# A change to a kernel

A Trainium2 kernel in raw Bass. Each change is traced through the code before it is run; then its result is given, and at the end why.

## The inputs

From the reference program:

~~~python
D_MODEL = 1024
BATCH = 1
SEQ = 512
DEPTH = 1
D_MIX = D_MODEL
HEAD_DIM = 64
ATTN_WIDTH = D_MIX // 2
CONV_WIDTH = D_MIX - ATTN_WIDTH
N_HEADS = ATTN_WIDTH // HEAD_DIM
N_KV_HEADS = 2
GQA_GROUP = N_HEADS // N_KV_HEADS
KV_WIDTH = N_KV_HEADS * HEAD_DIM
N_CONV_GROUPS = CONV_WIDTH // HEAD_DIM
WINDOW = 128
CONV_K = 3
IN_WIDTH = ATTN_WIDTH + 2 * KV_WIDTH + 3 * CONV_WIDTH
N_KEYS = 128
N_EXPERTS = N_KEYS * N_KEYS
PEER_HEADS = 8
PEER_TOPK = 16
D_KEY = 256
D_HALF = D_KEY // 2
PEER_CHUNK = 128
EPS = 1e-6
NEG = -1e30
DEPTH_2 = 2
N_MIXERS = 2
MLA_HEADS = 8
MLA_Q_LORA = 256
MLA_KV_LORA = 256
MLA_NOPE = 128
MLA_ROPE = 64
MLA_V = 128
ROPE_THETA = 10000.0
Q_BLOCK = 128
HGRN_HEADS = 8
HGRN_DK = D_MODEL // HGRN_HEADS
HGRN_DV = D_MODEL // HGRN_HEADS
HGRN_CHUNK = 64
D_FF = ((8 * D_MODEL // 3 + 255) // 256) * 256
D_PLE = 256
LN_EPS = 1e-5
RMS_EPS = 1e-6
DEEPNORM_ALPHA = (2 * DEPTH_2) ** 0.25
DEEPNORM_BETA = (8 * DEPTH_2) ** -0.25
_drawn_inputs = setup_inputs
def setup_inputs(seed=0):
    out = dict(first_inputs(seed))
    for name, value in second_inputs(seed + 1).items():
        if name != "x":
            out[name + "_2"] = value
    return out
def setup_inputs(seed=0):
    import zlib
    import numpy as np
    out = dict(_drawn_inputs(seed))
    spreads = {}
    factors = {'norm1_g': 3.454,
     'b_in': 3.007,
     'attn_sinks': 8.0,
     'attn_out_g': 5.021,
     'conv_out_g': 5.349,
     'b_out': 4.044,
     'norm2_g': 4.016,
     'final_g': 3.237,
     'mla_q_norm_2': 8.0,
     'mla_kv_norm_2': 8.0,
     'hgrn_lb_logits_2': 8.0,
     'hgrn_out_norm_2': 5.839}
    for name, (base, spread) in spreads.items():
        noise = np.random.default_rng([zlib.crc32(name.encode()), seed]).standard_normal(out[name].shape)
        drawn = base * np.exp(spread * noise) if base else spread * noise
        out[name] = __import__('jax').numpy.asarray(drawn.astype(out[name].dtype))
    for name, factor in factors.items():
        out[name] = (out[name] * factor).astype(out[name].dtype)
    return out
~~~

## The kernel

This version passes the check below. Parts that the changes do not touch are left out, as marked.

~~~python
import numpy as np
import concourse.bass as bass
from concourse import mybir
from contextlib import ExitStack
F32 = mybir.dt.float32
F32R = mybir.dt.float32r
U32 = mybir.dt.uint32
I32 = mybir.dt.int32
ALU = mybir.AluOpType
ACT = mybir.ActivationFunctionType
AX = mybir.AxisListType.X
PLANES = 74
P = 128
T = 512
D = 1024
KC = D // P
TB = T // P
RING = 4
SPLIT = 2
# ... lines 20 to 24 left out
EARLY = 18
# ... lines 26 to 45 left out
    for tb in ROUTES[1:]:
# ... lines 47 to 56 left out
ROW_PLANES = (48, 54, 58, 8, 12, 32, 36, 40)
# ... lines 58 to 60 left out
def place_rows():
# ... lines 62 to 65 left out
    while slot < down - 1:
# ... lines 67 to 73 left out
        add = dot + (1 if dot < down else 2)
# ... lines 75 to 86 left out
ROWS_AT = place_rows()
# ... lines 88 to 108 left out
FIRST = {}
# ... lines 110 to 114 left out
PRODUCTS += [("dqkv", 6), ("uv", 8), ("qk", 24), ("w_o", 8), ("ffn_in0", 2 * FF), ("ffn_down0", 8),
             ("ple_proj0", 8), ("ple_gate0", 8), ("hgrn", 32), ("hgrn_o", 8), ("ffn_in1", 2 * FF),
             ("ffn_down1", 8), ("ple_proj1", 8), ("ple_gate1", 8)]
PROD = {}
_p = 0
for _name, _n in PRODUCTS:
    PROD[_name] = _p
    _p += _n
# ... lines 123 to 128 stand in the diff
for _name, _n in NORMS:
    NSQ[_name] = _s0
    _s0 += _n
SPLITS = [("norm1", 8), ("mix", 8), ("norm2", 8), ("x_mla", 8), ("ckv", 2), ("cq", 2), ("o_mla", 8), ("mix0", 8),
          ("ff0", FF), ("p0", 2), ("ffn0", 8), ("x_hgrn", 8), ("o_hgrn", 8), ("mix1", 8), ("ff1", FF), ("p1", 2),
          ("ffn1", 8)]
# ... lines 135 to 156 left out
def build(nc, stream, ada_w, x_in, params, positions, expert_rows, ple_in, out, gate_map, gelu_map):
    with ExitStack() as ctx:
        def sb(name, shape, dt=F32):
            return ctx.enter_context(nc.sbuf_tensor(name, shape, dt))
        def sem(name):
            return ctx.enter_context(nc.semaphore(name))
        ps = ctx.enter_context(nc.psum_tensor("ps", [P, 8, T], F32))
# ... lines 164 to 166 left out
        X = sb("X", [P, KC, T])
# ... lines 168 to 175 left out
        A = sb("A", [P, PLANES, T])
# ... lines 177 to 179 left out
        ones = sb("ones", [P, P])
        pick_halves = sb("pick_halves", [P, 28 + P])
        pick_block = sb("pick_block", [P, P + 96])
# ... lines 183 to 190 left out
        early_root = sb("early_root", [P, len(NORMS) + 1])
# ... lines 192 to 214 left out
        sq_ready = sem("sq_ready")
        sq_used = sem("sq_used")
        root_ready = sem("root_ready")
# ... lines 218 to 220 left out
        scaled_ready = sem("scaled_ready")
        h_ready = sem("h_ready")
# ... lines 223 to 231 stand in the diff
        scores_ready = sem("scores_ready")
        shift_ready = sem("shift_ready")
# ... lines 234 to 303 left out
        def col(name, j=0, n=1):
            return par[:, COL[name] + j:COL[name] + j + n]
        def plane(i):
            return A[:, i, :]
# ... lines 308 to 310 left out
            def do(self, ins):
                ins.then_inc(self.sem, 1)
                self.n += 1
                return self.n
            def wait(self, n=None):
                self.eng.wait_ge(self.sem, self.n if n is None else n)
# ... lines 317 to 319 left out
        ADA_FIRST, ADA_RING, ADA_LAST, ADA_END, ADA_SUMS = 24, 44, 52, 32, (60, 62, 16, 18, 20, 22)
# ... lines 321 to 323 left out
        def ada_planes(g):
            first = ADA_FIRST + 8 * g if g < 4 else ADA_RING + 8 * (g % 2) if g < 8 else ADA_LAST if g < 11 else ADA_END
# ... lines 326 to 355 left out
        FIGURES = 52
        index = A[:, FIGURES, 0:P].bitcast(U32)
# ... lines 358 to 361 left out
        DOWN_BANKS, TURNED_BANKS = (2, 6, 0), (2, 3, 0, 1, 4, 5, 6, 7)
        SUM_PLANES = (62, 24, 26, 28)
        POS_AT, ROPE_AT, ROPE_STEPS, ROPE_EVERY, SIN_AT = 2, 8, 12, 4, 60
        def row_buffer(n):
            first = ROW_PLANES[ROWS_AT[n][1]]
# ... lines 367 to 373 stand in the diff
        SLOTS = 8
        def two(first, h):
            return plane(first + h % 2)
        def out_gate(h):
            return plane((HGT, HGT + 1, HVF + 1)[h % 3])
        def states(h, c):
            first = HSTATE + 2 * (h % 2) + c // 4
# ... lines 381 to 385 left out
        NORM = {}
        NORM.update(norm1=(68, 72), heads=(68, 16), norm2=(68, 72), final=(68, 72),
                    cq=(68, 72), ckv=(68, 73), mix0=(68, 72), ffn0=(68, 72), mix1=(68, 72),
                    ffn1=(68, 72))
        AFTER = {"mix0": "mla", "ffn0": "ffn0", "mix1": "hgrn", "ffn1": "ffn1"}
        eps_col = {1e-6: eps[:, 0:1], 1e-5: eps[:, 1:2]}
        def sm(unit, c, n=1):
# ... lines 393 to 398 stand in the diff
        BLOCKED = ("norm1", "norm2", "final", "ckv", "cq", "mix0", "ffn0", "mix1", "ffn1")
        def by_tb(ap):
            return ap.rearrange("p (b t) -> p b t", b=TB)
        def blocked_rstd(name):
            at = P if name == "cq" else 0
            return ps[:, 4:8, at:at + P]
        RELEASED = ("w_in", "w_out", "w_query", "dqkv", "ffn_in0", "ple_gate0", "ffn_in1", "ple_gate1")
# ... lines 406 to 412 stand in the diff
                return "ckv", KN + 4 * (t // 3) + j
            pair = (0, 0, 1, 2, 0, 3)[t]
# ... lines 415 to 439 left out
        def _(pe):
            mm = nc.tensor.matmul
# ... lines 442 to 450 left out
            def three(out_, left, right, start, stop):
                (lh, ll), (rh, rl) = left, right
                first = mm(out_, lh, rh, start=start, stop=False)
# ... lines 454 to 483 left out
            def linear(name, operand, kb=8, tiles=None, first=0, count=None, mean_of=None, begun=False,
                       fill=lambda: None, ready=None, whole=lambda k: X[:, k, :]):
                t0 = FIRST[tiles or name]
                p0 = p_first = PROD[name] + first
                pad = 8 * -(-kb // 8) if kb > 8 else kb
                n = dict(PRODUCTS)[name] if count is None else count
                body = max(SPLIT, 2 * pad // 8)
                per = body * 8 // pad
                def some(t0, p0, i, np_, released=False, first=True):
                    for q in range(np_):
                        p = p0 + q
                        if q == 0 and released:
                            if first:
                                unsplit(name, ready, whole)
                            continue
                        pe.wait_ge(bank_free, i * per + p + 1)
                        for b in range(kb):
                            s, w = divmod(q * pad + b, 8)
                            if w == 0:
                                tile_in(t0 + s, i * body)
                            wh, wl = (x[(t0 + s) % SPLIT][:, w, :] for x in (whi, wlo))
                            if p == p_first + released:
                                pe.wait_ge(lo_ready, SPL[operand] + b + 1)
                            begun, last = three(ps[:, p % 2, :], (wh, wl), (hi(operand, b), lo(operand, b)), b == 0,
                                                b == kb - 1)
                            if w == 0:
                                begun.then_inc(tiles_started, 1)
                        last.then_inc(product_ready, 1)
                loops = n // per
# ... lines 513 to 526 stand in the diff
                        some(t0, p0, 0, per, released=True, first=not begun)
                    with pe.Fori(int(name in RELEASED), loops) as i:
                        some(t0, p0, i, per)
                    if n > loops * per:
                        some(t0 + loops * body, p0 + loops * per, 0, n - loops * per)
                else:
                    some(t0, p0, 0, n)
            def release(last):
                pe.wait_ge(product_ready, last)
                pe.sem_inc(tiles_started, 1)
# ... lines 537 to 547 stand in the diff
                if g >= 2:
                    pe.wait_ge(root_ready, g - 1)
# ... lines 550 to 560 stand in the diff
                for i in range(i0, i1):
                    c, j = NSQ["heads"] + i, HEADS_ORDER[i]
                    pe.wait_ge(sq_ready, c + 1)
                    mm(ps[:, 7, :], pick_halves[:, 28 - 4 * j:28 + P - 4 * j], plane(NORM["heads"][0] + c % 4),
                       start=i == 0, stop=i == KC - 1).then_inc(sq_used, 1)
            def spread(j):
                pe.wait_ge(rstd_ready, NUMBER["heads"] + 1)
                if j >= 4:
                    pe.wait_ge(scaled_ready, SCALED["heads"] + j - 3)
                mm(ps[:, 4 + j % 4, :], spread_halves[:, j, :], plane(NORM["heads"][1]), start=True, stop=True)\
# ... lines 571 to 576 stand in the diff
                        .then_inc(rstd_spread, 1)
            def ada_columns(part):
# ... lines 579 to 588 left out
            def ada_direct(part):
                bank, tiles = ada_bank(part), ada_planes(2 * part + 1)
# ... lines 591 to 919 left out
            for m in range(16):
# ... lines 921 to 935 left out
                for g in range(2):
                    for kb in range(n + 1):
                        last = mm(ps[:, 6, g * P:(g + 1) * P], A[:, VM + 2 * pair + g, kb * P:(kb + 1) * P],
                                  A[:, MPT[m % 2] + g, kb * P:(kb + 1) * P], start=kb == 0, stop=kb == n)
                last.then_inc(o_ready, 1)
            out_part("w_o", "o_mla", 0, 6, 8, 0)
# ... lines 942 to 948 stand in the diff
                    p, t = PROD[f"ple_proj{i}"] + q, FIRST[f"ple_proj{i}"] + q // 4
                    if q % 4 == 0:
                        tile_in(t)
                    pe.wait_ge(bank_free, p + 1)
                    for b in range(2):
                        wh, wl = (x[t % SPLIT][:, q % 4 * 2 + b, :] for x in (whi, wlo))
                        if q == 0:
                            pe.wait_ge(lo_ready, SPL[f"p{i}"] + b + 1)
                        begun, last = three(ps[:, p % 2, :], (wh, wl), (hi(f"p{i}", b), lo(f"p{i}", b)), b == 0, b == 1)
                        if q % 4 == 0 and b == 0:
                            begun.then_inc(tiles_started, 1)
                    last.then_inc(product_ready, 1)
            def ffn_and_ple(i):
                spread_rstd(f"mix{i}")
# ... lines 963 to 970 stand in the diff
                linear(f"ple_gate{i}", f"ffn{i}", ready=lambda k: pe.wait_ge(h_ready, KC * LN[f"ffn{i}"] + k + 1))
            ffn_and_ple(0)
            def hgrn_part(h, part, k0, k1):
                t, p = FIRST["hgrn"] + 4 * h + part, PROD["hgrn"] + 4 * h + part
# ... lines 975 to 987 left out
            def hgrn_first(k0, k1):
                unsplit("hgrn", lambda k: pe.wait_ge(residual_ready, RES["ple0"] + k + 1), lambda k: X[:, k, :], k0, k1)
# ... lines 990 to 1007 left out
            def hgrn_deltas(h):
                if h:
                    pe.wait_ge(state_ready, (NCH - 1) * h)
                for c in range(NCH - 1):
# ... lines 1012 to 1014 left out
                    ins = mm(ps[:, 3 + 2 * odd, w], A[r, HKT, w], A[r, HV + h % 2, w], start=True, stop=True)
# ... lines 1016 to 1050 left out
            for i in range(HEADS + 2):
                a, b, c = i, i - 1, i - 2
                for s in range(SLOTS):
# ... lines 1054 to 1065 left out
                    if c >= 0:
                        if s == 0:
                            hgrn_out(c)
                        if s == 2:
# ... lines 1070 to 1072 left out
                            mm(ps[:, 2, :], ones[:], plane(HSQ), start=True, stop=True).then_inc(hsum_ready, 1)
                    if 0 <= b < HEADS:
# ... lines 1075 to 1079 left out
                        if s == 1:
                            pe.wait_ge(bank_free, 2 + PROD["hgrn"] + 4 * b + VALUE + 1)
# ... lines 1082 to 1084 left out
                            pe.wait_ge(vt_taken, b + 1)
                            hgrn_deltas(b)
                        if s >= 1:
# ... lines 1088 to 1094 stand in the diff
        def _(act):
            fn = nc.scalar.activation
            def take(name, j, out_, func=ACT.Copy, **kw):
                p = PROD[name] + j
                act.wait_ge(product_ready, p + 1)
                fn(out_, ps[:, p % 2, :], func, **kw).then_inc(bank_free, 1)
            def norm(name, src, ready, width, eps):
                squares(name, src, ready)
                root(name, width, eps)
            def squares(name, src, ready):
# ... lines 1105 to 1107 left out
                for j in range(k):
                    c = NSQ[name] + j
                    if c >= 4:
                        act.wait_ge(sq_used, c - 3)
                    ready(j)
                    fn(plane(NORM[name][0] + c % 4), src(j), ACT.Square).then_inc(sq_ready, 1)
            def root(name, width, eps):
                k = SUMMED[name]
                g = NUMBER[name]
                act.wait_ge(sq_used, NSQ[name] + k)
                if name in BLOCKED:
                    fn(A[:, NORM[name][1], 0:P], ps[:, 2 + g % 2, 0:P], ACT.Sqrt, scale=1.0 / width,
                       bias=eps_col[eps]).then_inc(root_ready, 1)
                else:
                    fn(plane(NORM[name][1]), ps[:, 7, :], ACT.Sqrt, scale=1.0 / width, bias=eps_col[eps])\
                        .then_inc(root_ready, 1)
            def high(name, src, ready, func=ACT.Copy, **kw):
                for j in range(dict(SPLITS)[name]):
                    ready(j)
                    fn(hi(name, j), src(j), func, **{k: x(j) for k, x in kw.items()}).then_inc(hi_ready, 1)
# ... lines 1128 to 1162 left out
            def win_exps(u):
# ... lines 1164 to 1170 left out
                for g in range(4):
                    last = fn(pv[:, g, lo:2 * P], ps[:, 2 + g // 2, (g % 2) * 256 + lo:(g % 2) * 256 + 256], ACT.Exp,
                              bias=sm(u, g), accum_out=sm(u, 12 + g))
# ... lines 1174 to 1368 left out
            for b in range(TB):
# ... lines 1370 to 1373 left out
                bank = DOWN_BANKS[b - 1] if b else 4
# ... lines 1375 to 1393 left out
            def take_values(name, at, first):
                for j in range(2 * TB):
                    act.wait_ge(product_ready, PROD[name] + at + j + 1)
                    fn(A[:, first + 4 * (j % 2):first + 4 * (j % 2) + 4, j // 2 * P:j // 2 * P + P],
                       ps[:, j, :].rearrange("p (h e) -> p h e", h=4), ACT.Copy).then_inc(bank_free, 1)
# ... lines 1399 to 1403 left out
            scale = 192 ** -0.5
            def mla_exps(m):
# ... lines 1406 to 1409 left out
                for g in range(2):
                    last = fn(A[:, MPROBS[m % 2] + g, 0:(n + 1) * P], ps[:, 2 + g, 0:(n + 1) * P], ACT.Exp,
                              bias=sm(m, g), scale=scale, accum_out=sm(m, 12 + g))
                last.then_inc(exp_ready, 1)
            def mla_turned(m):
                w = (mla_unit(m)[0] + 1) * P
                fn(A[:, MPT[m % 2]:MPT[m % 2] + 2, 0:w], ps[:, 4:6, 0:w], ACT.Copy).then_inc(pt_taken, 1)
            def mla_out(m):
                n, pair = mla_unit(m)
                fn(A[:, OM + 2 * pair:OM + 2 * pair + 2, n * P:(n + 1) * P],
                   ps[:, 6, 0:2 * P].rearrange("p (c t) -> p c t", c=2), ACT.Copy).then_inc(o_taken, 1)
            def high_pair(pair):
                act.wait_ge(o_taken, UNITS + 4 * pair + 4)
                for j in range(2 * pair, 2 * pair + 2):
                    fn(hi("o_mla", j), plane(OM + j), ACT.Copy).then_inc(hi_ready, 1)
# ... lines 1425 to 1429 left out
            def mla_first():
                for i in range(PAIR_PRODUCTS, PAIR_PRODUCTS + 2):
# ... lines 1432 to 1442 stand in the diff
                    scaled(j)
                    act.wait_ge(scaled_ready, SCALED[name] + j + 1)
# ... lines 1445 to 1453 stand in the diff
                        act.wait_ge(product_ready, i * 4 + p + 1)
                        fn(plane(SG + j), ps[:, p % 2, :], ACT.Silu).then_inc(bank_free, 1)
                        act.wait_ge(product_ready, i * 4 + p + 2)
                        fn(plane(UU + j), ps[:, (p + 1) % 2, :], ACT.Copy).then_inc(bank_free, 1)
                        act.wait_ge(ff_ready, i * 2 + FF * f + j + 1)
# ... lines 1459 to 1470 stand in the diff
                    if j < KC:
                        take(f"ple_gate{f}", j, plane(TMPG + j), ACT.Sigmoid)
                    if f == 0 and j:
                        act.wait_ge(residual_ready, RES["ple0"] + j)
                        fn(hi("x_hgrn", j - 1), X[:, j - 1, :], ACT.Copy).then_inc(hi_ready, 1)
            ffn_and_ple(0)
            for i in range(HEADS + 3):
                a, b, c, d = i, i - 1, i - 2, i - 3
                if 0 <= b < HEADS:
# ... lines 1480 to 1482 left out
                    act.wait_ge(bank_free, 2 + PROD["hgrn"] + 4 * b + OUT_GATE + 1)
# ... lines 1484 to 1487 left out
                    fn(plane(HKT), ps[:, 2, :], ACT.Copy).then_inc(kt_taken, 1)
                if 0 <= c < HEADS:
# ... lines 1490 to 1497 left out
                    fn(plane(HSQ), ps[:, 4, :], ACT.Square).then_inc(hsq_ready, 1)
                    act.sem_inc(intra_taken, 1)
                if 0 <= b < HEADS:
# ... lines 1501 to 1503 left out
                    fn(two(HV, b), ps[:, 2, :], ACT.Copy).then_inc(vt_taken, 1)
                if 0 <= d < HEADS:
                    act.wait_ge(gated_ready, d + 1)
                    fn(hi("o_hgrn", d), two(HO, d), ACT.Copy).then_inc(hi_ready, 1)
                if a < HEADS:
# ... lines 1509 to 1514 left out
                    fn(two(HK, a), ps[:, p % 2, :], ACT.Sigmoid, scale=-1.0).then_inc(bank_free, 1)
                if 0 <= c < HEADS:
# ... lines 1517 to 1519 left out
                    fn(plane(HRS), ps[:, 2, :], ACT.Sqrt, scale=1.0 / P, bias=eps_col[1e-6]).then_inc(hroot_ready, 1)
                if a < HEADS:
# ... lines 1522 to 1532 left out
                    for lv in range(LEVELS):
                        e = a * LEVELS + lv
                        act.wait_ge(gap_ready, e + 1)
                        x = plane(HE + e % (2 * LEVELS))
                        fn(x, x, ACT.Exp).then_inc(gap_exp, 1)
                        if lv == 2:
# ... lines 1539 to 1546 stand in the diff
            v = nc.vector
            own = Steps(dve, dve_step)
            def taken(name, j):
                dve.wait_ge(bank_free, 2 + PROD[name] + j + 1)
            def inverse(name):
                dve.wait_ge(root_ready, NUMBER[name] + 1)
                r = A[:, NORM[name][1], 0:P] if name in BLOCKED else plane(NORM[name][1])
                v.reciprocal(r, r).then_inc(rstd_ready, 1)
            def scaled(name, j, src, gain, dst):
# ... lines 1556 to 1561 stand in the diff
                else:
                    rstd = plane(NORM[name][1])
                    dve.wait_ge(rstd_ready, NUMBER[name] + 1)
                v.scalar_tensor_tensor(out=dst, in0=src, scalar=gain, in1=rstd, op0=ALU.mult, op1=ALU.mult)\
                    .then_inc(scaled_ready, 1)
            def low(name, j, src, shift=None):
                dve.wait_ge(hi_ready, SPL[name] + j + 1)
                h = hi(name, j).bitcast(F32)
                if shift is None:
                    ins = v.tensor_tensor(lo(name, j), src, h, ALU.subtract)
                else:
                    ins = v.scalar_tensor_tensor(out=lo(name, j), in0=src, scalar=shift, in1=h, op0=ALU.add,
                                                 op1=ALU.subtract)
                ins.then_inc(lo_ready, 1)
# ... lines 1576 to 1591 left out
            t0, t1, t2 = small[:, 32:40], small[:, 40:48], small[:, 48:56]
# ... lines 1593 to 1610 left out
            def ada_accumulate(g, k0=0, k1=4):
                part, half = divmod(g, 2)
                tiles = ada_planes(g)
                total = ada_partial(part)
# ... lines 1615 to 1618 left out
                for k in range(k0, k1):
# ... lines 1620 to 1623 left out
                    if c == 0:
                        ins = v.tensor_scalar(total, tiles[:, k, :], cs[:, c:c + 1], None, ALU.mult)
                    else:
                        ins = v.scalar_tensor_tensor(out=total, in0=tiles[:, k, :], scalar=cs[:, c:c + 1], in1=total,
# ... lines 1628 to 1997 left out
            scale = 192 ** -0.5
            def mla_shift(m):
# ... lines 2000 to 2006 left out
                v.tensor_scalar(sm(m, 0, 2), sm(m, 0, 2), -scale, None, ALU.mult).then_inc(shift_ready, 1)
# ... lines 2008 to 2024 left out
                if m in ROTATING:
                    rotate(ROTATING[m])
# ... lines 2027 to 2061 stand in the diff
                layer_norm(f"mix{f}", "ln_mix_g", "ln_mix_b")
                ff_hi, ff_lo = parts[f"ff{f}"]
                with dve.Fori(0, FF // 2) as i:
                    for j in range(2):
                        dve.wait_ge(bank_free, i * 4 + 2 + PROD[f"ffn_in{f}"] + 2 * j + 2)
                        v.tensor_tensor(gated[:, j, :], plane(SG + j), plane(UU + j), ALU.mult).then_inc(ff_ready, 1)
# ... lines 2068 to 2073 left out
                dve.wait_ge(h_ready, KC * LN[f"mix{f}"] + KC)
                residual(f"ffn_down{f}", TMPD, f"ffn{f}")
                layer_norm(f"ffn{f}", "ln_ffn_g", "ln_ffn_b")
                dve.wait_ge(h_ready, KC * LN[f"ffn{f}"] + KC)
                def add_ple(j):
# ... lines 2079 to 2081 left out
                    v.tensor_tensor(X[:, j, :], X[:, j, :], plane(TMPP + j), ALU.add).then_inc(residual_ready, 1)
# ... lines 2083 to 2126 left out
            def keep_pairs(h, lv):
# ... lines 2128 to 2131 left out
                if lv == 0:
                    if h >= 2:
                        dve.wait_ge(intra_ready, h - 1)
                    ins = v.tensor_tensor(kept, pairs, mask.unsqueeze(1).broadcast_to([P, TB, P]), ALU.mult)
                else:
                    dve.wait_ge(masked_ready, u)
                    ins = v.copy_predicated(kept, mask.bitcast(U32).unsqueeze(1).broadcast_to([P, TB, P]), pairs)
# ... lines 2139 to 2204 left out
        def _(pool):
# ... lines 2206 to 2227 left out
            def split(slot, n, i=0, held=True):
# ... lines 2229 to 2233 left out
                g.tensor_scalar(h[:], raw[:], 1.0, 0.0, ALU.mult, ALU.add).then_inc(whi_ready, 1)
                pool.wait_ge(whi_ready, i * RING + n + 1)
                g.tensor_tensor(rest[:], raw[:], h[:].bitcast(F32), ALU.subtract).then_inc(split_ready, 1)
            def loaded(n):
                pool.wait_ge(weights_loaded[n % RING], 16 * (n // RING + 1))
# ... lines 2239 to 2244 stand in the diff
                    with pool.Fori(0, loops) as i:
                        for n in range(n0, n0 + RING):
                            split(n % RING, n, i)
                for n in range(n0 + loops * RING, n1):
# ... lines 2249 to 2282 left out
            done = 3
            for name in UNSPLIT[1:]:
# ... lines 2285 to 2287 left out
                if name == "dqkv":
                    begun = tile_at(ROWS_AT[0][GATHER]) + 1
                    split_tiles(done, FIRST["up"] + begun)
                    for t in range(begun, NKEY + 2):
                        split((FIRST["up"] + t) % RING, FIRST["up"] + t)
                        for slot in range(UP_SLOTS):
                            if tile_at(slot) + 1 == t:
                                for row in rows_at(slot, GATHER):
                                    gather(row)
                    for m in range(NKEY):
                        if m + 2 < NKEY:
                            low_weights(FIRST["down"] + m + 2)
                        for row in rows_at(UP_SLOTS + m, GATHER):
                            gather(row)
# ... lines 2302 to 2309 stand in the diff
                if name == "dqkv":
                    for j in (0, 2, 4):
                        pool.wait_ge(sq_ready, NSQ["final"] + j + 2)
                        total, other = (plane(NORM["final"][0] + (NSQ["final"] + j + k) % 4) for k in range(2))
                        g.tensor_tensor(total, total, other, ALU.add).then_inc(pairs_added, 1)
# ... lines 2315 to 2335 left out
            done = FIRST["hgrn_o"] + 2
            for name in ("ffn_in1", "ple_gate1"):
# ... lines 2338 to 2344 stand in the diff
        @block.sync
        def _(sp):
# ... lines 2347 to 2352 left out
            sp.dma_start(X[:], x_in).then_inc(x_loaded, 16)
# ... lines 2354 to 2365 left out
            def refills(n0, n1):
                loops = (n1 - n0) // RING
# ... lines 2368 to 2397 left out
            done = FIRST["keys"] + RING + 2
            for name in UNSPLIT[3:]:
                refills(done, FIRST[name] + RING)
                refill_unsplit(name)
                done = FIRST[name] + RING + 1
# ... lines 2403 to 2492 left out
~~~

## The check

Each version is built for the chip and then run in the instruction-level simulator with its race detector on. The run must end, and the outputs must be finite and agree with the reference within bounds. A version can fail by a data race, a semaphore race, a deadlock, NaN or inf, wrong values, a read of memory that it has not written, or a refusal by the build. The simulator fills memory that was never written with NaN and refuses most reads of bytes that still belong to an earlier tile. The race detector takes semaphore waits and drains, with what follows from them, as order. Queue order serves between TensorE's matmuls and transposes, except in the row-tile case below; on another engine it does not order a compute instruction's write after an earlier compute instruction's read, whatever the distance. It also counts as data races, when nothing orders them, two engines on one PSUM bank and 32-partition quadrant, reads included; two matmuls from different row tiles of one tiling mode into one bank and quadrant; and two Pool instructions in which different Q7 cores both read or both write the same 16 partitions, the cores being counted from each operand's start partition. A wait on an engine's compute instruction covers its earlier compute instructions. Most reads of SBUF or PSUM bytes last written under another tensor's name are refused, padding included.

## Change 1, to the kernel above

~~~diff
--- before.py
+++ after.py
@@ -123,6 +123,7 @@
 NORMS = [("norm1", KC), ("heads", KC), ("norm2", KC), ("final", KC), ("ckv", 2), ("cq", 2), ("mix0", KC), ("ffn0", KC),
          ("mix1", KC), ("ffn1", KC)]
 SUMMED = dict(NORMS)
+FIRST_MEAN = 5
 NUMBER = {_name: _i for _i, (_name, _) in enumerate(NORMS)}
 NSQ = {}
 _s0 = 0
@@ -223,9 +224,19 @@
         residual_ready = sem("residual_ready")
         mean_ready = sem("mean_ready")
         total_ready = sem("total_ready")
-        squares_added = sem("squares_added")
+        deviations_ready = sem("deviations_ready")
+        late_ready = sem("late_ready")
+        ln_squares = sem("ln_squares")
+        ln_added = sem("ln_added")
+        ln_summed = sem("ln_summed")
+        shift_sums = sem("shift_sums")
+        shift_taken = sem("shift_taken")
+        shift_spread = sem("shift_spread")
+        shift_copied = sem("shift_copied")
+        recentered = sem("recentered")
+        pool_recentered = sem("pool_recentered")
+        variance_ready = sem("variance_ready")
         pairs_added = sem("pairs_added")
-        centered_ready = sem("centered_ready")
         shifted_ready = sem("shifted_ready")
         v_turned = sem("v_turned")
         v_taken = sem("v_taken")
@@ -367,7 +378,7 @@
             return A[:, first:first + 4, :].rearrange("p a t -> p (a t)")
         DOWN, COS, SIN, ANG, POS, CQN, CKN, QN, QR, QS, KN, VM, OM = 16, 64, 65, 66, 62, 27, 29, 40, 48, 52, 56, 0, 8
         MPROBS, MPT = (16, 18), (68, 70)
-        TMPO, CENTER, SG, UU, TMPD, TMPG, TMPP, PRAW = 40, 56, 16, 18, 0, 40, 48, 66
+        TMPO, SG, UU, TMPD, TMPG, TMPP, PRAW = 40, 16, 18, 0, 40, 48, 66
         HQ, HLF, HK, HVF, HG, HKH, HKT, HV, HGT, HE, HM, HMASK = 16, 18, 20, 22, 24, 26, 27, 28, 30, 32, 44, 46
         HSTATE, HO, HSQ, HRS = 48, 52, 54, 55
         FORGET, VALUE, OUT_GATE, QUERY = range(4)
@@ -393,6 +404,16 @@
             return small[:, 64 + 16 * (unit % 2) + c:64 + 16 * (unit % 2) + c + n]
         TOTAL, SQUARES = 72, 73
         LN = {"mix0": 0, "ffn0": 1, "mix1": 2, "ffn1": 3}
+        OF_RESIDUAL = {"mla": "mix0", "ffn0": "ffn0", "hgrn": "mix1", "ffn1": "ffn1"}
+        CENTER = {"mix0": 56, "ffn0": 8, "mix1": 24, "ffn1": 8}
+        SQ_PLANES = {"mix0": 68, "ffn0": 68, "mix1": 16, "ffn1": 68}
+        LATE = {"mix0": 30, "ffn0": 66, "mix1": 20, "ffn1": 66}
+        SHIFT = 64
+        RECENTERED, ON_POOL = (0, 1, 2, 4, 6), (3, 5, 7)
+        shift_rows, shift_square, variance = (A[:, TOTAL, a * P:(a + 1) * P] for a in (1, 2, 3))
+        shift_all = ps[:, 4:8, P:2 * P]
+        def ln_square(name, j):
+            return plane(SQ_PLANES[name] + j % 4) if j else plane(SQUARES)
         spread_halves = A[:, PQ:PQ + 2, :].rearrange("p a (j m) -> p (a j) m", m=P)
         SCALED = NSQ
         PACKED = {"heads": pick_halves}
@@ -406,7 +427,6 @@
         UNSPLIT = ("w_in", "w_out", "w_query", "dqkv", "ffn_in0", "ple_gate0", "hgrn", "ffn_in1", "ple_gate1")
         RES = {"w_out": 0, "peer": 8, "mla": 16, "ffn0": 24, "ple0": 32, "hgrn": 40, "ffn1": 48, "ple1": 56}
         WIN_ORDER = (0, 2, 1, 3)
-        RESIDUALS = ("mla", "ffn0", "hgrn", "ffn1")
         def qk_product(i):
             t, j = divmod(i, 4)
             if t % 3 == 1:
@@ -513,14 +533,11 @@
                 if mean_of:
                     if not begun:
                         some(t0, p0, 0, per)
-                    with pe.Fori(1, loops) as i:
+                    with pe.Fori(1, loops - 1) as i:
                         some(t0, p0, i, per)
-                    pe.wait_ge(total_ready, 1 + list(RESIDUALS).index(mean_of))
-                    mm(ps[:, 4, :], ones[:], plane(TOTAL), start=True, stop=False)
-                    pe.wait_ge(residual_ready, RES[mean_of] + KC)
-                    mm(ps[:, 4, :], ones[:], X[:, KC - 1, :], start=False, stop=True).then_inc(mean_ready, 1)
-                    if mean_of in ("mla", "hgrn"):
-                        busy(3, 2)
+                    pe.wait_ge(total_ready, 1 + LN[OF_RESIDUAL[mean_of]])
+                    mm(ps[:, 4, :], ones[:], plane(TOTAL), start=True, stop=True).then_inc(mean_ready, 1)
+                    some(t0 + (loops - 1) * body, p0 + (loops - 1) * per, 0, per)
                     fill()
                 elif loops > 1:
                     if name in RELEASED:
@@ -537,11 +554,27 @@
             def busy(bank, n):
                 for _ in range(n):
                     mm(ps[:, bank, P:T], ident[:], scan_keep[:, P:T], start=True, stop=True)
-            def block_sums(name, src, first, last):
+            def block_sums(name, src, first, last, bank=None):
                 for tb in range(TB):
-                    done = mm(ps[:, 2 + NUMBER[name] % 2, 0:P], pick_block[:, 96 - 32 * tb:96 + P - 32 * tb],
+                    done = mm(ps[:, bank or 2 + NUMBER[name] % 2, 0:P], pick_block[:, 96 - 32 * tb:96 + P - 32 * tb],
                               src[:, tb * P:(tb + 1) * P], start=first and tb == 0, stop=last and tb == TB - 1)
                 return done
+            def ln_sums(name):
+                i = LN[name]
+                pe.wait_ge(ln_added, (KC - 2) * (i + 1))
+                block_sums(name, plane(SQUARES), True, False)
+                pe.wait_ge(late_ready, i + 1)
+                block_sums(name, plane(LATE[name]), True, False, bank=5)
+                pe.wait_ge(deviations_ready, KC * (i + 1))
+                block_sums(name, plane(CENTER[name] + KC - 1), False, True, bank=5).then_inc(shift_sums, 1)
+                pe.wait_ge(ln_squares, KC * (i + 1))
+                block_sums(name, ln_square(name, KC - 1), False, True).then_inc(ln_summed, 1)
+            def spread_shift(name):
+                pe.wait_ge(shift_taken, LN[name] + 1)
+                for tb in range(TB):
+                    row = slice(32 * tb, 32 * tb + 1)
+                    mm(shift_all[:, tb, :], ones[row, :], shift_rows[row, :], start=True, stop=True)\
+                        .then_inc(shift_spread, 1)
             def sums(name):
                 k = SUMMED[name]
                 g = NUMBER[name]
@@ -550,11 +583,6 @@
                 for j in range(k):
                     c = NSQ[name] + j
                     squares = plane(NORM[name][0] + c % 4)
-                    if name in LN and j >= 4:
-                        if j % 2 == 0:
-                            pe.wait_ge(squares_added, 2 * LN[name] + j // 2 - 1)
-                            block_sums(name, squares, False, j == k - 2).then_inc(sq_used, 2)
-                        continue
                     pe.wait_ge(sq_ready, c + 1)
                     block_sums(name, squares, j == 0, j == k - 1).then_inc(sq_used, 1)
             def head_sums(i0, i1):
@@ -571,6 +599,8 @@
                     .then_inc(spread_ready, 1)
             def spread_rstd(name):
                 pe.wait_ge(rstd_ready, NUMBER[name] + 1)
+                if name in LN:
+                    pe.wait_ge(shift_copied, LN[name] + 1)
                 for tb in range(TB):
                     row = slice(32 * tb, 32 * tb + 1)
                     mm(blocked_rstd(name)[:, tb, :], ones[row, :], A[row, NORM[name][1], 0:P], start=True, stop=True)\
@@ -942,7 +972,8 @@
             out_part("w_o", "o_mla", 1, 4, 8, 4)
             linear("w_o", "o_mla", mean_of="mla", begun=True)
             release(PROD["w_o"] + 8)
-            sums("mix0")
+            ln_sums("mix0")
+            spread_shift("mix0")
             busy(3, 2)
             def ple_products(i, q0, q1):
                 for q in range(q0, q1):
@@ -963,8 +994,10 @@
                 busy(3, 2)
                 linear(f"ffn_in{i}", f"mix{i}", ready=lambda k: pe.wait_ge(h_ready, KC * LN[f"mix{i}"] + k + 1))
                 linear(f"ffn_down{i}", f"ff{i}", kb=FF, mean_of=f"ffn{i}", fill=lambda: ple_products(i, 0, 1))
-                sums(f"ffn{i}")
-                ple_products(i, 1, 3)
+                ln_sums(f"ffn{i}")
+                ple_products(i, 1, 2)
+                spread_shift(f"ffn{i}")
+                ple_products(i, 2, 3)
                 spread_rstd(f"ffn{i}")
                 ple_products(i, 3, 8)
                 release(PROD[f"ple_proj{i}"] + 8)
@@ -1088,7 +1121,8 @@
                             hgrn_pairs(b, s - 1)
             linear("hgrn_o", "o_hgrn", mean_of="hgrn", begun=True)
             release(PROD["hgrn_o"] + 8)
-            sums("mix1")
+            ln_sums("mix1")
+            spread_shift("mix1")
             busy(3, 2)
             ffn_and_ple(1)
         @block.scalar
@@ -1432,11 +1466,32 @@
                     take_qk(i)
             attention(UNITS, 16, mla_exps, mla_turned, mla_out, mla_extra, mla_first)
             high_pair(3)
-            for j in range(KC):
-                take("w_o", j, plane(TMPO + j))
+            def take_residual(stage, tmp, name, fill=lambda: None):
+                i, g = LN[name], NUMBER[name]
+                def square(j):
+                    if j > 4:
+                        act.wait_ge(ln_added, (KC - 2) * i + j - 4)
+                    act.wait_ge(deviations_ready, KC * i + j + 1)
+                    fn(ln_square(name, j), plane(CENTER[name] + j), ACT.Square).then_inc(ln_squares, 1)
+                for j in range(KC):
+                    take(stage, j, plane(tmp + j))
+                    if j == FIRST_MEAN:
+                        fn(early_root[:, g:g + 1], ones[:, 0:1], ACT.Sqrt)
+                        for m in range(FIRST_MEAN):
+                            square(m)
+                    if j == KC - 2:
+                        for m in range(FIRST_MEAN, KC - 1):
+                            square(m)
+                fill()
+                square(KC - 1)
+            take_residual("w_o", TMPO, "mix0")
             def layer_norm(name, g, b, rooted=lambda: None, scaled=lambda j: None):
                 i = LN[name]
-                norm(name, lambda j: plane(CENTER + j), lambda j: act.wait_ge(centered_ready, KC * i + j + 1), D, 1e-5)
+                act.wait_ge(variance_ready, i + 1)
+                fn(A[:, NORM[name][1], 0:P], variance, ACT.Sqrt, scale=1.0 / D, bias=eps_col[1e-5]).then_inc(root_ready, 1)
+                act.wait_ge(recentered, len(RECENTERED) * i + 1)
+                fn(plane(SHIFT).rearrange("p (b t) -> p b t", b=TB), shift_all, ACT.Copy, scale=-1.0 / D)\
+                    .then_inc(shift_copied, 1)
                 rooted()
                 bias = [col(b, KC * int(name[-1]) + j) for j in range(KC)]
                 for j in range(KC):
@@ -1445,9 +1500,8 @@
                     fn(X[:, j, :], X[:, j, :], ACT.Identity, bias=bias[j]).then_inc(h_ready, 1)
                 high(name, lambda j: X[:, j, :], lambda j: act.wait_ge(h_ready, KC * i + j + 1))
             def ffn_and_ple(f):
-                act.wait_ge(residual_ready, RES[AFTER[f"mix{f}"]] + KC)
+                layer_norm(f"mix{f}", "ln_mix_g", "ln_mix_b")
                 act.dma_start(A[:, PRAW:PRAW + 2, :], ple_in[f]).then_inc(p_loaded, 16)
-                layer_norm(f"mix{f}", "ln_mix_g", "ln_mix_b")
                 with act.Fori(0, FF // 2) as i:
                     for j in range(2):
                         p = PROD[f"ffn_in{f}"] + 2 * j
@@ -1459,12 +1513,10 @@
                         fn(parts[f"ff{f}"][0][:, bass.ds(i * 2 + j, 1), :], gated[:, j:j + 1, :], ACT.Copy)\
                             .then_inc(hi_ready, 1)
                 high(f"p{f}", lambda j: plane(PRAW + j), lambda j: act.wait_ge(p_loaded, 16 * (f + 1)))
-                for j in range(KC):
-                    take(f"ffn_down{f}", j, plane(TMPD + j))
                 def take_ple(j0, j1):
                     for j in range(j0, j1):
                         take(f"ple_proj{f}", j, plane(TMPP + j))
-                take_ple(0, 1)
+                take_residual(f"ffn_down{f}", TMPD, f"ffn{f}", lambda: take_ple(0, 1))
                 layer_norm(f"ffn{f}", "ln_ffn_g", "ln_ffn_b", lambda: take_ple(1, 3),
                            lambda j: take_ple(2 + j, 3 + j) if j in (1, 2, 3, 4, 5) else None)
                 for j in range(KC + 1):
@@ -1539,8 +1591,7 @@
                             if a >= 3:
                                 act.wait_ge(gated_ready, a - 2)
                             take("hgrn", 4 * a + OUT_GATE, out_gate(a))
-            for j in range(KC):
-                take("hgrn_o", j, plane(TMPO + j))
+            take_residual("hgrn_o", TMPO, "mix1")
             ffn_and_ple(1)
         @block.vector
         def _(dve):
@@ -1556,6 +1607,10 @@
                 if name in BLOCKED:
                     rstd, src, dst = blocked_rstd(name), by_tb(src), by_tb(dst)
                     dve.wait_ge(rstd_spread, TB * (BLOCKED.index(name) + 1))
+                    if name in LN and j in ON_POOL:
+                        dve.wait_ge(pool_recentered, len(ON_POOL) * LN[name] + ON_POOL.index(j) + 1)
+                    elif name in LN:
+                        dve.wait_ge(recentered, len(RECENTERED) * LN[name] + RECENTERED.index(j) + 1)
                 elif name in PACKED:
                     rstd = ps[:, 4 + j % 4, :]
                     dve.wait_ge(spread_ready, KC * list(PACKED).index(name) + j + 1)
@@ -2027,35 +2082,81 @@
             for j in range(6, KC):
                 low("o_mla", j, plane(OM + j))
             def residual(stage, tmp, to):
-                total = plane(TOTAL)
+                name = OF_RESIDUAL[to]
+                i = LN[name]
+                total, squares = plane(TOTAL), plane(SQUARES)
+                def deviation(j):
+                    dve.wait_ge(mean_ready, i + 1)
+                    dve.wait_ge(residual_ready, RES[to] + j + 1)
+                    v.scalar_tensor_tensor(out=plane(CENTER[name] + j), in0=ps[:, 4, :], scalar=-1.0 / (P * FIRST_MEAN),
+                                           in1=X[:, j, :], op0=ALU.mult, op1=ALU.add).then_inc(deviations_ready, 1)
+                def add_square(j):
+                    dve.wait_ge(ln_squares, KC * i + j + 1)
+                    if j > 1:
+                        dve.wait_ge(ln_added, (KC - 2) * i + j - 1)
+                    v.tensor_tensor(squares, squares, ln_square(name, j), ALU.add).then_inc(ln_added, 1)
                 for j in range(KC):
                     taken(stage, j)
                     v.scalar_tensor_tensor(out=X[:, j, :], in0=X[:, j, :], scalar=ALPHA, in1=plane(tmp + j),
                                            op0=ALU.mult, op1=ALU.add).then_inc(residual_ready, 1)
-                    if 1 <= j < KC - 1:
+                    if 1 <= j < FIRST_MEAN:
                         dve.wait_ge(residual_ready, RES[to] + j + 1)
                         own.wait()
                         ins = v.tensor_tensor(total, X[:, 0, :] if j == 1 else total, X[:, j, :], ALU.add)
-                        if j < KC - 2:
+                        if j < FIRST_MEAN - 1:
                             own.do(ins)
                         else:
                             ins.then_inc(total_ready, 1)
+                    if j == FIRST_MEAN:
+                        for m in range(FIRST_MEAN + 1):
+                            deviation(m)
+                        for m in range(1, 4):
+                            add_square(m)
+                    elif j > FIRST_MEAN:
+                        deviation(j)
+                    if j == KC - 2:
+                        for m in range(4, KC - 1):
+                            add_square(m)
+                        dve.wait_ge(deviations_ready, KC * i + KC - 1)
+                        v.tensor_tensor(plane(LATE[name]), plane(CENTER[name] + FIRST_MEAN),
+                                        plane(CENTER[name] + FIRST_MEAN + 1), ALU.add).then_inc(late_ready, 1)
             def layer_norm(name, gain, bias):
                 i = LN[name]
-                dve.wait_ge(mean_ready, i + 1)
-                dve.wait_ge(residual_ready, RES[AFTER[name]] + KC)
-                for j in range(KC):
-                    v.scalar_tensor_tensor(out=plane(CENTER + j), in0=ps[:, 4, :], scalar=-1.0 / D, in1=X[:, j, :],
-                                           op0=ALU.mult, op1=ALU.add).then_inc(centered_ready, 1)
-                for j in (4, 6):
-                    c = NSQ[name] + j
-                    dve.wait_ge(sq_ready, c + 2)
-                    total = plane(NORM[name][0] + c % 4)
-                    v.tensor_tensor(total, total, plane(NORM[name][0] + c % 4 + 1), ALU.add).then_inc(squares_added, 1)
+                dve.wait_ge(shift_sums, i + 1)
+                v.tensor_copy(shift_rows, ps[:, 5, 0:P]).then_inc(shift_taken, 1)
+                dve.wait_ge(shift_taken, i + 1)
+                own.do(v.scalar_tensor_tensor(out=shift_square, in0=shift_rows, scalar=-1.0 / D, in1=shift_rows,
+                                              op0=ALU.mult, op1=ALU.mult))
+                own.wait()
+                dve.wait_ge(ln_summed, i + 1)
+                v.tensor_tensor(variance, shift_square, ps[:, 2 + NUMBER[name] % 2, 0:P], ALU.add)\
+                    .then_inc(variance_ready, 1)
+                def recenter(j):
+                    dve.wait_ge(deviations_ready, KC * i + j + 1)
+                    c = plane(CENTER[name] + j)
+                    if j == 0:
+                        dve.wait_ge(shift_spread, TB * (i + 1))
+                        ins = v.scalar_tensor_tensor(out=by_tb(c), in0=shift_all, scalar=-1.0 / D, in1=by_tb(c),
+                                                     op0=ALU.mult, op1=ALU.add)
+                    else:
+                        dve.wait_ge(shift_copied, i + 1)
+                        ins = v.tensor_tensor(c, c, plane(SHIFT), ALU.add)
+                    ins.then_inc(recentered, 1)
+                def scale(j):
+                    scaled(name, j, plane(CENTER[name] + j), col(gain, KC * int(name[-1]) + j), X[:, j, :])
+                recenter(0)
                 inverse(name)
-                dve.wait_ge(centered_ready, KC * (i + 1))
-                for j in range(KC):
-                    scaled(name, j, plane(CENTER + j), col(gain, KC * int(name[-1]) + j), X[:, j, :])
+                recenter(1)
+                scale(0)
+                recenter(2)
+                scale(1)
+                scale(2)
+                recenter(4)
+                scale(3)
+                scale(4)
+                recenter(6)
+                for j in range(5, KC):
+                    scale(j)
                 for j in range(KC):
                     low(name, j, X[:, j, :])
             def ffn_and_ple(f):
@@ -2239,6 +2340,13 @@
                 pool.wait_ge(split_ready, n)
                 pool.sem_inc(whi_ready, 1)
                 pool.sem_inc(split_ready, 1)
+            def recenter(name):
+                i = LN[name]
+                pool.wait_ge(shift_copied, i + 1)
+                for j in ON_POOL:
+                    pool.wait_ge(deviations_ready, KC * i + j + 1)
+                    c = plane(CENTER[name] + j)
+                    g.tensor_tensor(c, c, plane(SHIFT), ALU.add).then_inc(pool_recentered, 1)
             def split_tiles(n0, n1):
                 loops = (n1 - n0) // RING
                 if loops:
@@ -2302,8 +2410,12 @@
                 else:
                     split_tiles(done, n)
                 loaded(n)
+                if name == "ple_gate0":
+                    recenter("ffn0")
                 split((n + 1) % RING, n + 1)
                 done = n + 2
+                if name == "ffn_in0":
+                    recenter("mix0")
                 if name != "hgrn":
                     split((n + 2) % RING, n + 2, held=False)
                     done = n + 3
@@ -2338,7 +2450,11 @@
                 n = FIRST[name]
                 split_tiles(done, n)
                 loaded(n)
+                if name == "ple_gate1":
+                    recenter("ffn1")
                 split((n + 1) % RING, n + 1)
+                if name == "ffn_in1":
+                    recenter("mix1")
                 split((n + 2) % RING, n + 2, held=False)
                 done = n + 3
             split_tiles(done, NTILES)
~~~

### Trace

1. Hunks in order.
- FIRST_MEAN=5 is added.
- New semaphores replace squares_added and centered_ready.
- CENTER becomes a table, joined by SQ_PLANES, LATE, SHIFT=64, RECENTERED, ON_POOL. Three slices of plane 72 and shift_all (banks 4-7, columns 128:256) are named.
- linear's mean moves before the last loop trip.
- ln_sums (bank 2 or 3, plus bank 5) and spread_shift are added; sums loses its LN branch; spread_rstd gains a wait.
- ACT gets take_residual and a new layer_norm; the PRAW DMA moves after layer_norm.
- DVE gets a new residual and layer_norm, and scaled gets waits.
- Pool recenters j=3,5,7.

2. Algebra. The mean is that of planes 0-4: scalar -1/(128*5), with `total` accumulated for j=1..4 and plane 0 folded in at j=1. The deviations of planes 0-4 therefore sum to zero per token, so S = d5+d6+d7. `late` holds d5+d6, and ln_sums adds CENTER+7. The variance sum is Σd² - S²/D, and shift_square = (S·-1/D)·S. Recentering adds -S/D. ACT takes sqrt with scale 1/D. All of this agrees with a layer norm.

3. PE loop. For w_o, kb=8, body=2, per=2, loops=4. For ffn_down, FF=22, pad=24, body=6, per=2, loops=4. The head trip does products 0,1; `Fori(1, loops - 1)` does i=1,2, products 2-5; the tail `some(t0 + 3*body, p0 + 6, 0, per)` does 6,7. Body is even, so weight slots keep their parity, and p%2 holds too. The lo_ready test compares `p` with `p_first`, so the tail does not repeat it, and in the loop it only waits again for values already met.

4. Does the early mean deadlock? PE waits total_ready, made at DVE j=4, which needs products 0-4 taken; those are already issued. DVE at j=5 takes product 5, also issued, then waits mean_ready. ACT takes 5, then squares 0-4, needing deviations_ready, which DVE makes at j=5. This chain moves.

5. Square ring, LN i. Squares 1,2,3,4 land at +1,+2,+3,+0, and 0 in plane 73. Square 5 reuses +1 and waits ln_added 6i+1 (add_square(1) finished). Square 6 waits 6i+2, square 7 waits 6i+3. DVE adds 1-3 at j=5 and 4-6 at j=6: six increments, equal to KC-2. add_square(6) needs ACT's square 6, which needs deviation 6, issued earlier in the same DVE trip. ACT reaches it after take 6, and PE issued product 6 after the mean. No cycle. The running add waits its own predecessor: `ln_added, (KC - 2) * i + j - 1`.

6. Sums. SQUARES opens a group in bank 2 (mix0, mix1) or 3 (ffn). `late` opens bank 5, then CENTER+7 closes it, then square 7 closes the first group. The groups sit in different banks, so start in one clears nothing of the other. Both operands exist: late_ready, and deviations_ready KC(i+1). Earlier readers of bank 5 are behind the waited DVE work, which itself waited ACT's bank_free on this stage.

7. Does spread_shift collide in banks 4-7? DVE read bank 4 for deviations before shift_sums could be waited, and bank 5 before shift_taken; PE waits shift_taken. DVE's recenter(0) reads all four banks after shift_spread. ACT's copy reads them only after `recentered, len(RECENTERED) * i + 1`. PE writes rstd columns only after rstd_ready (a later DVE instruction) and `shift_copied`. Start clears bits, not data. Each row tile tb owns bank 4+tb. Ordered.

8. Variance bank: DVE reads bank 2 for mix while busy(3,2) writes bank 3. For ffn it reads bank 3, while PE meanwhile writes banks 0,1 and 4-7. No conflict. After the copy of bank 5 to shift_rows, the wait on shift_taken orders the read of shift_rows, and own.do with own.wait that of shift_square. The root goes to columns 0:128 of plane 72, the three slices to 128:512; none overlap, and total's PE read is behind mean_ready.

9. Order in ffn. ACT: take down 7, ple 0, square 7. PE: down 7, ple 0 (needs down 6 taken), ln_sums, ple 1, spread_shift, ple 2 (needs ple 0 taken), spread_rstd. ACT's layer_norm copies the shift before take_ple(1,3). PE needs neither ple 1 nor ple 2 taken before spread_rstd. No cycle.

10. Pool placement. For ple_gate, recenter comes before split(n+1), whose slot is released only after ple product 7, which ACT takes only amid scaling; the order is right. The second ple_proj tile needs the first started, done in the fill. For ffn_in, split(n+1) comes first, and its slot is freed by release after w_o or hgrn_o, independent of recentering. scaled(3) waits pool_recentered 3i+1, 5 waits 3i+2, 7 waits 3i+3: counts match.

11. Pool overwrites d3, d5, d7 in place. Readers: ACT squares (before the shift_copied instruction), PE block sums of CENTER+7 (shift_sums, then recentered, then shift_copied), DVE `late` reading d5 (also before recentered). All covered. Operands are SBUF fp32 from partition 0: legal on GpSimd, which the Trainium skill's PSUM page bars only from PSUM.

12. Plane 66 is LATE and PRAW. DVE's low of p reads 66 and DVE later writes it, where queue order does not serve; but DVE waits residual_ready and deviations_ready of its own later instructions, which cover the read. The f=1 DMA follows mix1's norm, far behind PE's reading of it. SHIFT over COS (64): DVE's rotations are covered by variance_ready. Rewriting SHIFT at the next norm: Pool's reads were waited by DVE's scaled.

13. Which planes hold hi/lo parts is in left-out lines. CENTER 8-15 and squares 68-71 are now live during ffn_down. With 44 planes for ff, SG/UU at 16-19 and 66-73 used otherwise, a range such as 20-63 fits beside them. For mix1, 16-31 hold hgrn head planes, finished before hgrn_o's product 5. Plane 30 for mix0 cannot be settled from print; CKN is at 29-30, long consumed.

14. Counters dropped: sq_ready and sq_used for LN norms were the last in NSQ, so no later printed wait counts on them. root_ready, rstd_ready, rstd_spread and scaled_ready keep one, one, four and eight per norm. early_root has 11 columns and g reaches 9. RECENTERED order 0,1,2,4,6 matches the issue order of recenter.

15. Weighing: no printed line yields a race, cycle or wrong value. The riskiest new access is the shared use of banks 4-7 by recenter(0), ACT's shift copy and spread_rstd, closed by the recentered and `shift_copied` waits. What remains is plane aliasing in unprinted tables. The forecast is a pass.

Verdict before the run: it passes the check (chance of passing: 80 in 100).

### Result

The version passed the check. It also gave the right result on a Trainium2 chip.

## Why change 1 passed

A near version failed with a data race:

~~~text
PsumBankConflict: PSUM bank conflict (core 0): DVE READ(ps) and the earlier Activation READ(ps) both use PSUM bank 4, partitions 0-31, and nothing orders them: the earlier instruction is Activation instruction #2030 and engine DVE is only synchronized with Activation instructions through #2028.
Prior Instruction I-10638 : ACT Activation wait:S[shift_spread]>=4 out=[dt.float32@A_set+32768:[[37888, 128], [1, 512]]] in=[dt.float32@ps_set+2176:[[4096, 128], [512, 4], [1, 128]], 0, -0.0009765625, 0] func=ActivationFunctionType.Copy  update:S[shift_copied]++1
[cut]
~~~

From that version to this one:

~~~diff
--- before.py
+++ after.py
@@ -600,4 +600,6 @@
             def spread_rstd(name):
                 pe.wait_ge(rstd_ready, NUMBER[name] + 1)
+                if name in LN:
+                    pe.wait_ge(shift_copied, LN[name] + 1)
                 for tb in range(TB):
                     row = slice(32 * tb, 32 * tb + 1)
@@ -1488,5 +1490,5 @@
                 act.wait_ge(variance_ready, i + 1)
                 fn(A[:, NORM[name][1], 0:P], variance, ACT.Sqrt, scale=1.0 / D, bias=eps_col[1e-5]).then_inc(root_ready, 1)
-                act.wait_ge(shift_spread, TB * (i + 1))
+                act.wait_ge(recentered, len(RECENTERED) * i + 1)
                 fn(plane(SHIFT).rearrange("p (b t) -> p b t", b=TB), shift_all, ACT.Copy, scale=-1.0 / D)\
                     .then_inc(shift_copied, 1)
@@ -2131,9 +2133,14 @@
                     .then_inc(variance_ready, 1)
                 def recenter(j):
-                    dve.wait_ge(shift_spread, TB * (i + 1))
                     dve.wait_ge(deviations_ready, KC * i + j + 1)
-                    c = by_tb(plane(CENTER[name] + j))
-                    v.scalar_tensor_tensor(out=c, in0=shift_all, scalar=-1.0 / D, in1=c, op0=ALU.mult, op1=ALU.add)\
-                        .then_inc(recentered, 1)
+                    c = plane(CENTER[name] + j)
+                    if j == 0:
+                        dve.wait_ge(shift_spread, TB * (i + 1))
+                        ins = v.scalar_tensor_tensor(out=by_tb(c), in0=shift_all, scalar=-1.0 / D, in1=by_tb(c),
+                                                     op0=ALU.mult, op1=ALU.add)
+                    else:
+                        dve.wait_ge(shift_copied, i + 1)
+                        ins = v.tensor_tensor(c, c, plane(SHIFT), ALU.add)
+                    ins.then_inc(recentered, 1)
                 def scale(j):
                     scaled(name, j, plane(CENTER[name] + j), col(gain, KC * int(name[-1]) + j), X[:, j, :])
~~~

The weakest place is the shift in banks 4-7. DVE and ACT both read `shift_all` there, then PE writes the rstd columns and DVE reads them.

In the near version both sides read `shift_all` behind `shift_spread`, and neither read waited on the other. The message names ACT #2030, the copy, against a DVE read on bank 4, partitions 0-31, with DVE synchronized only through #2028. The DVE instruction is not named; likely it is a `recenter`. All five DVE recenters there (planes 0, 1, 2, 4 and 6) read `shift_all`; the other three are on Pool and read plane `SHIFT`.

Here only `recenter(0)` reads PSUM. ACT's copy follows it through `act.wait_ge(recentered, len(RECENTERED) * i + 1)`. The other DVE recenters wait `dve.wait_ge(shift_copied, i + 1)` and read plane `SHIFT` in SBUF. `recenter(1)` comes before `scale(0)`, so DVE's rstd reads also follow the copy. PE's writes wait `pe.wait_ge(shift_copied, LN[name] + 1)`.

The deciding rule, that reads by two engines on one bank and quadrant conflict, comes from the stated check and the message. The Trainium skill's page on PSUM agrees: ScalarE and VectorE reads in one bank and quadrant collide on trn2. The near version on a chip: not run.

The trace in hindsight. The forecast was right. Step 7 decided it, by the chain `shift_spread`, `recentered`, `shift_copied`. It did not follow `scaled`'s later reads of banks 4-7, which `recenter(1)` orders. Step 10's slot release, step 12's low of p and step 13's "a range such as 20-63 fits" rested on left-out lines or a guess. The pass settles the doubt about plane 30 and the plane aliasing for the simulator's check.

To carry over. When a PSUM value is copied to SBUF so that other engines can share it, check that every other engine's read of those banks, and the next write into them, is ordered with the copy, reads against reads included.
